# A change to a kernel

A Trainium2 kernel in raw Bass. Each change is traced through the code before it is run; then its result is given, and at the end why.

## The inputs

From the reference program:

~~~python
D_MODEL = 1024
BATCH = 1
SEQ = 512
DEPTH = 1
DEC_BATCH = 8
DEC_SEQ = 16
PAST_LEN = 512
CHUNK = 64
N_HEADS = 8
N_KV_HEADS = 2
HEAD_DIM = 64
GROUP = N_HEADS // N_KV_HEADS
ATT_WIDTH = N_HEADS * HEAD_DIM
KV_WIDTH = N_KV_HEADS * HEAD_DIM
N_IDX_HEADS = 8
IDX_DIM = 64
MAX_TOPK = 256
Q_BLOCK = 128
N_BUCKETS = 32
MAX_DISTANCE = 128
RW_HEADS = 8
RW_HEAD = 64
RW_WIDTH = RW_HEADS * RW_HEAD
DECAY_LORA = 64
AAA_LORA = 64
GATE_LORA = 128
GN_EPS = 64e-5
D_FF = 4 * D_MODEL
NORM_EPS = 1e-6
NEG = -1e30
RW_SPLITS = (RW_WIDTH, RW_WIDTH, RW_WIDTH, DECAY_LORA, AAA_LORA, GATE_LORA)
RW_COLS = sum(RW_SPLITS)
IN_SPLITS = (ATT_WIDTH, KV_WIDTH, KV_WIDTH, N_IDX_HEADS * IDX_DIM, IDX_DIM, N_IDX_HEADS,
             RW_COLS, D_MODEL, D_MODEL)
IN_COLS = sum(IN_SPLITS)
kernel_name = "dsa_rwkv7_gated_streaming_step"
_drawn_inputs = setup_inputs
def setup_inputs(seed: int = 0) -> dict:
    key = jax.random.key(seed)
    keys = iter(jax.random.split(key, 40))
    def nrm(shape, scale):
        return scale * jax.random.normal(next(keys), shape, jnp.float32)
    def unif(shape, lo, hi):
        return jax.random.uniform(next(keys), shape, jnp.float32, lo, hi)
    D = D_MODEL
    return {
        "x_prompt": nrm((BATCH, SEQ, D), 1.0),
        "x_sample": nrm((DEC_BATCH, DEC_SEQ, D), 1.0),
        "cache_k": nrm((DEPTH, DEC_BATCH, PAST_LEN, N_KV_HEADS, HEAD_DIM), 1.0),
        "cache_v": nrm((DEPTH, DEC_BATCH, PAST_LEN, N_KV_HEADS, HEAD_DIM), 1.0),
        "cache_kidx": nrm((DEPTH, DEC_BATCH, PAST_LEN, IDX_DIM), 1.0),
        "state_wkv": nrm((DEPTH, DEC_BATCH, RW_HEADS, RW_HEAD, RW_HEAD), 0.1),
        "state_shift": nrm((DEPTH, DEC_BATCH, 1, RW_COLS), 1.0),
        "rel_bias": nrm((N_BUCKETS, N_HEADS), 0.5),
        "norm1_g": 1.0 + nrm((DEPTH, D), 0.02),
        "w_in": nrm((DEPTH, D, IN_COLS), D ** -0.5),
        "w_att_out": nrm((DEPTH, ATT_WIDTH, D), ATT_WIDTH ** -0.5),
        "mu_shift": unif((DEPTH, RW_COLS), 0.0, 1.0),
        "w0": unif((DEPTH, RW_WIDTH), -6.0, 0.0),
        "w_decay_up": nrm((DEPTH, DECAY_LORA, RW_WIDTH), 0.1),
        "a0": nrm((DEPTH, RW_WIDTH), 0.1),
        "w_a_up": nrm((DEPTH, AAA_LORA, RW_WIDTH), AAA_LORA ** -0.5),
        "w_g_up": nrm((DEPTH, GATE_LORA, RW_WIDTH), GATE_LORA ** -0.5),
        "k_k": 0.85 + nrm((DEPTH, RW_WIDTH), 0.02),
        "k_a": 1.0 + nrm((DEPTH, RW_WIDTH), 0.02),
        "r_k": nrm((DEPTH, RW_HEADS, RW_HEAD), 0.1),
        "lnx_w": 1.0 + nrm((DEPTH, RW_WIDTH), 0.02),
        "lnx_b": nrm((DEPTH, RW_WIDTH), 0.01),
        "w_rw_out": nrm((DEPTH, RW_WIDTH, D), RW_WIDTH ** -0.5),
        "w_out": nrm((DEPTH, D, D), D ** -0.5),
        "norm2_g": 1.0 + nrm((DEPTH, D), 0.02),
        "w_ff1": nrm((DEPTH, D, D_FF), D ** -0.5),
        "w_ff2": nrm((DEPTH, D_FF, D), D_FF ** -0.5),
        "norm_f_g": 1.0 + nrm((D,), 0.02),
    }
def setup_inputs(seed=0):
    import zlib
    import numpy as np
    out = dict(_drawn_inputs(seed))
    spreads = {}
    factors = {'k_k': 8.388,
     'k_a': 2.899,
     'lnx_w': 8.0,
     'lnx_b': 46.39,
     'norm2_g': 3.243,
     'norm_f_g': 9.666,
     'rel_bias': 3.666}
    for name, (base, spread) in spreads.items():
        noise = np.random.default_rng([zlib.crc32(name.encode()), seed]).standard_normal(out[name].shape)
        drawn = base * np.exp(spread * noise) if base else spread * noise
        out[name] = __import__('jax').numpy.asarray(drawn.astype(out[name].dtype))
    for name, factor in factors.items():
        out[name] = (out[name] * factor).astype(out[name].dtype)
    return out
~~~

## The kernel

This version passes the check below. Parts that the changes do not touch are left out, as marked.

~~~python
from contextlib import ExitStack
import numpy as np
import concourse.bass as bass
from concourse import mybir
from concourse.alu_op_type import AluOpType as ALU
F32 = mybir.dt.float32
F32R = mybir.dt.float32r
BF16 = mybir.dt.bfloat16
ACT = mybir.ActivationFunctionType
D, SEQ, NB, DSEQ, PAST = 1024, 512, 8, 16, 512
TS = NB * DSEQ
T = SEQ + TS
# ... lines 13 to 27 left out
WIN_TILES = 25
U_GATE = 2 * WIN_TILES
U_OUT = U_GATE + 6 * KD
# ... lines 31 to 44 left out
for _n, _w in (("g1", 8), ("g2", 8), ("gf", 8), ("mu", 14), ("w0", 4), ("a0", 4), ("k_k", 4), ("k_a", 4),
               ("r_k", 4), ("lnw", 4), ("lnb", 4)):
# ... lines 47 to 65 left out
U_BRANCH = U_GATE + 4 * KD
def stream_at(u):
    if U_GATE <= u < U_BRANCH:
        c, k = divmod(u - U_GATE, 4)
        return U_GATE + 6 * c + k
    if U_BRANCH <= u < U_OUT:
        c, k = divmod(u - U_BRANCH, 2)
        return U_GATE + 6 * c + 5 - k
# ... lines 74 to 154 left out
def build(nc, dram):
# ... lines 156 to 216 left out
    kh = at("kh", W0 + 31.75, [P, T])
# ... lines 218 to 264 left out
    def v(name, i):
        return vec[:, VEC[name][0] + i:VEC[name][0] + i + 1]
    with ExitStack() as ctx:
# ... lines 268 to 296 left out
        exps_set, a_set, rkb_set, rkb_mm, prep_set, bonus_set = (
            sem("exps_set"), sem("a_set"), sem("rkb_set"), sem("rkb_mm"), sem("prep_set"), sem("bonus_set"))
# ... lines 299 to 301 left out
        inv_t_first, first_turned, inv_first = sem("inv_t_first"), sem("first_turned"), sem("inv_first")
# ... lines 303 to 335 left out
        def _(sp):
# ... lines 337 to 365 left out
            load_units(RAW, U_GATE + 4)
            sp.wait_ge(bonus_set, 4)
# ... lines 368 to 396 left out
            for u in range(U_GATE + 4, U_OUT):
                load_at(u)
                d = (u - U_GATE - 5) // 2
                if u == U_GATE + 8:
# ... lines 401 to 404 left out
                if u % 2 and 2 <= d - S_FIRST + 2 < NB:
                    load_k(d - S_FIRST + 2)
                if u % 2 and 2 <= d - S_FIRST + 1 < NB:
                    load_v(d - S_FIRST + 1)
            load_units(U_OUT, N_UNITS)
        @block.gpsimd
        def _(pool):
            nc.gpsimd.memset(ones_w[:], 1.0).then_inc(ready, 1)
            pool.wait_ge(ready, 1)
            def split(slot, landed, used, high, hi=w_hi, lo=w_lo):
                r, s = slot % RAW, slot % SPLIT
                pool.wait_ge(w_landed[r], landed)
                if used is not None:
                    pool.wait_ge(w_used, used)
                nc.gpsimd.tensor_tensor(hi[:, s, 0:LEAD], w_raw[:, r, 0:LEAD], ones_w[:], ALU.mult).then_inc(w_high, 1)
                nc.gpsimd.tensor_scalar(hi[:, s, LEAD:], w_raw[:, r, LEAD:], 1.0, 1.0, ALU.mult, ALU.mult).then_inc(w_high, 1)
                pool.wait_ge(w_high, 2 * high)
                nc.gpsimd.tensor_tensor(lo[:, s, :], w_raw[:, r, :], hi[:, s, :].bitcast(F32),
                                        ALU.subtract).then_inc(w_split, 1)
            def split_units(lo, hi):
                u = lo
                while u < hi and (u % RAW or u < RAW or hi - u < 2 * RAW):
                    split(u, 16 * (u // RAW + 1), u - SPLIT + 1 if u >= SPLIT else None, u + 1)
                    u += 1
                if u < hi:
                    with pool.Fori(u // RAW, hi // RAW) as i:
                        for r in range(RAW):
                            split(r, i * 16 + 16, i * RAW + (r - SPLIT + 1), i * RAW + (r + 1))
                    for u in range(hi // RAW * RAW, hi):
                        split(u, 16 * (u // RAW + 1), u - SPLIT + 1, u + 1)
            for u in range(SPLIT):
                split(u, 16, None, u + 1)
            for u in range(2):
                split(2 + u, 16, None, 3 + u, w_hi_2, w_lo_2)
            split_units(RAW, U_GATE + 2)
            pool.wait_ge(masks_in, 16)
            def norm_y(i):
                t = TILE_AT[i]
                y = ar[:, :, t, 1, :].rearrange("q j (p d) -> q j p d", p=2)
                rs = y_rs[:, t, :].rearrange("q (j p o) -> q j p o", j=4, o=1).to_broadcast([P, 4, 2, HD])
                pool.wait_ge(y_rs_set, i + 1)
                nc.gpsimd.tensor_tensor(y, y, rs, ALU.mult).then_inc(y_normed, 1)
            def decay_samples(n):
                new = s_all[:, 2 * n:2 * n + 2]
                decay = pc[:, :, 8 + 2 * n:10 + 2 * n].rearrange("p j (e o) -> p e j o", o=1).to_broadcast([P, 2, 4, HD])
                pool.wait_ge(s_added, n + 1)
# ... lines 451 to 457 stand in the diff
                    if n >= 2:
                        pool.wait_ge(part_mm, 2 * users[n - 2] + 2)
                    m = e_masks[:, E_MERGE + level * HD:E_MERGE + (level + 1) * HD]
                    nc.gpsimd.tensor_tensor(merge[n % 2][:], br[i % 2][:, :, 0, :], over_heads(m, NH), ALU.mult).then_inc(merge_set, 1)
                if i:
                    norm_y(i - 1)
# ... lines 464 to 474 stand in the diff
                    pool.wait_ge(gn_scaled, j + 1)
                    nc.gpsimd.tensor_tensor(y, y, tiles_p(bonus[:, j, :]), ALU.add).then_inc(gn_bonus, 1)
                    pool.wait_ge(gn_read, j + 1)
                    pool.wait_ge(gn_bonus, j + 1)
                    nc.gpsimd.tensor_tensor(y, y, tiles_p(gate_j[:]), ALU.mult).then_inc(gn_full, 1)
            split_units(U_BRANCH + 2, N_UNITS)
        @block.tensor
        def _(pe):
            mm, tr = nc.tensor.matmul, nc.tensor.transpose
            def gemm(u, out, first, last, x_hi, x_lo, k0, slot=None, each=None):
                pe.wait_ge(w_split, u + 1)
                s = u % SPLIT if slot is None else slot
                for b in range(4):
                    if each is not None:
                        sems, base_ = each
                        pe.wait_ge(sems[b % len(sems)], base_ + b // len(sems) + 1)
                    w_h, w_l = w_hi[:, s, b * P:(b + 1) * P], w_lo[:, s, b * P:(b + 1) * P]
                    for n, (w_, x_) in enumerate(((w_h, x_hi), (w_h, x_lo), (w_l, x_hi))):
                        go, end = first and b == 0 and n == 0, last and b == 3 and n == 2
                        mm(out[:, 0:CUT], w_, x_[:, k0 + b, 0:CUT], start=go, stop=end)
                        done = mm(out[:, CUT:T], w_, x_[:, k0 + b, CUT:T], start=go, stop=end)
                done.then_inc(w_used, 1)
            pe.wait_ge(mean_in, 16)
            for n, (k, sem_, count) in enumerate(((0, sum_set, 1), (2, sum_set, 2), (4, sum_set, 3), (7, sq_ready, KD))):
                pe.wait_ge(sem_, count)
                mm(wk_lo[:, 0:CUT], mean_d, sq[:, k, 0:CUT], start=n == 0, stop=n == 3)
                done = mm(wk_lo[:, CUT:T], mean_d, sq[:, k, CUT:T], start=n == 0, stop=n == 3)
            done.then_inc(sq_used, 1)
            pe.wait_ge(table_in, 16 * N_TABLE)
            mm(wk_hi[0:NH, 0:CUT], rb[:], onehot[:, 0:CUT], start=True, stop=True)
            mm(wk_hi[0:NH, CUT:LINE], rb[:], onehot[:, CUT:LINE], start=True, stop=True).then_inc(line_mm, 1)
            for n in range(5):
                mm(tile_acc[1][:, 0:CUT], mean_d, sq[:, 7, 0:CUT], start=True, stop=True)
            def first_tiles(half):
                his, los = (w_hi, w_hi_2)[half], (w_lo, w_lo_2)[half]
                pe.wait_ge(w_split, 2 * half + 2)
                for b in range(4):
                    k = 4 * half + b
                    pe.wait_ge(h_low[k % 2], k // 2 + 1)
                    for t in range(2):
                        w_h, w_l = his[:, t, b * P:(b + 1) * P], los[:, t, b * P:(b + 1) * P]
                        for n, (w_, x_) in enumerate(((w_h, h_hi), (w_h, h_lo), (w_l, h_hi))):
                            go, end = k == 0 and n == 0, k == KD - 1 and n == 2
                            mm(tile_acc[t][:, 0:CUT], w_, x_[:, k, 0:CUT], start=go, stop=end)
                            done = mm(tile_acc[t][:, CUT:T], w_, x_[:, k, CUT:T], start=go, stop=end)
                        if b == 3:
# ... lines 521 to 552 left out
            def codes(j):
                if j == 0:
                    pe.wait_ge(codes_ready, 1)
                    pe.wait_ge(ss_out, 1)
                if j >= 1:
                    pe.wait_ge(ksq_max, j)
                if j >= 2:
                    pe.wait_ge(bonus_set, j - 1)
                js = slice(j * P, (j + 1) * P)
                for cols in (slice(0, CUT), slice(CUT, T)):
                    for half, out in ((slice(0, HD), wk_lo), (slice(HD, P), wk_hi)):
                        done = mm(out[:, cols], lora[half, js], xlora[half, cols], start=True, stop=True)
                done.then_inc(codes_mm, 1)
            def key_squares(j):
                pe.wait_ge(ksq_set, j + 1)
                mm(wk_lo[:, 0:CUT], head_sum[:], e1[:, 0:CUT], start=True, stop=True)
                mm(wk_lo[:, CUT:T], head_sum[:], e1[:, CUT:T], start=True, stop=True).then_inc(ksq_mm, 1)
            def bonus_sums(j):
                pe.wait_ge(rkb_set, j + 1)
                if j + 1 < 4:
                    pe.wait_ge(rates_set, 2 * (j + 2))
                else:
                    pe.wait_ge(bonus_set, j)
                r = rx[:, j % 2, :]
                mm(wk_hi[:, 0:CUT], head_sum[:], r[:, 0:CUT], start=True, stop=True)
                mm(wk_hi[:, CUT:T], head_sum[:], r[:, CUT:T], start=True, stop=True).then_inc(rkb_mm, 1)
            first_tiles(0)
            first_tiles(1)
            for n in range(1, WIN_TILES):
                if n >= 2:
                    pe.wait_ge(*freed(n - 2))
                    gemm(2 * n, tile_acc[n % 2], True, False, h_hi, h_lo, 0)
                score_units(*SCORE_GAPS.get((n, 0), (0, 0)))
                sample_steps(*SAMPLE_GAPS.get((n, 0), (0, 0)))
                if n >= 2:
                    gemm(2 * n + 1, tile_acc[n % 2], False, True, h_hi, h_lo, 4)
                if phase(n - 1)[1] == 2 and 1 <= phase(n - 1)[0] <= 4:
                    bonus_sums(phase(n - 1)[0] - 1)
                score_units(*SCORE_GAPS.get((n, 1), (0, 0)))
                sample_steps(*SAMPLE_GAPS.get((n, 1), (0, 0)))
                if n == 1:
                    pe.wait_ge(const_in, 16 * N_CONST)
                    pe.wait_ge(*freed(0))
                    pe.wait_ge(rms_root, 1)
                    for t in range(NT):
                        done = tr(wk[:, 0, t * NH:(t + 1) * NH], wit[HD:HD + NH, t * P:(t + 1) * P], ident[HD:HD + NH, HD:HD + NH])
                    done.then_inc(wi_turned, 1)
                j, step = phase(n)
                if step == 0 and 1 <= j <= 4:
# ... lines 602 to 608 stand in the diff
                return slice(HD * c, HD * c + HB)
            def second(c):
                return slice(HD * c + HB, HD * c + HD)
            def lone(out, lhsT, rhs, start):
                return mm(out, lhsT, rhs, start=start, stop=True, skip_group_check=True)
            QUADRANTS = ((0, 0), (1, 1), (0, 1), (1, 0))
            def pe_pairs(i, which):
                t = TILE_AT[i]
                if which == 0:
                    if i:
                        pe.wait_ge(inv_set, 2 * stage(i - 1, merges(i - 1)))
                    else:
                        pe.wait_ge(*freed(WIN_TILES - 2))
                        pe.wait_ge(*freed(WIN_TILES - 1))
                        pe.wait_ge(prep_set, 4)
                bank, src = (512, bt) if which == 0 else (0, kt)
                for j in range(4):
                    for n, (c, p) in enumerate(QUADRANTS):
                        done = mm(acc[half(c), p, bank + j * P:bank + (j + 1) * P],
                                  src[half(p), j, t * P + HD * c:t * P + HD * c + HD], ar[half(p), j, t, :, half(c)],
                                  start=True, stop=True)
                        if j == 3 and n >= 2:
                            done.then_inc(pair_mm[p], 1)
            def pe_turn(i, n):
                t = TILE_AT[i]
                bank = wk[:, 2 + n // 2, :]
                for j in range(4):
                    done = tr(bank[:, j * P:(j + 1) * P], (vt, bt, kt)[n][:, j, t * P:(t + 1) * P], ident)
                done.then_inc(turn_mm, 1)
            def pe_first(i):
                for p in range(2):
                    pe.wait_ge(inv_t_first, 2 * i + p + 1)
                    for j in range(4):
                        for c in range(2):
                            done = mm(acc[half(c), p, 512 + j * HD:512 + (j + 1) * HD], invs[i % 2][half(c), p, 1, j, :],
                                      ident[half(c), half(c)], start=True, stop=True)
                    done.then_inc(first_turned, 1)
            def pe_part(i, level, p):
                n = stage(i, level)
                if level:
                    pe.wait_ge(inv_set, 2 * (n - 1) + p + 1)
                else:
                    pe.wait_ge(inv_first, 2 * i + p + 1)
                    pe.wait_ge(pair_set, 4 * i + 3 + p)
                if level == 4:
                    for j in range(4):
                        for c in range(2):
# ... lines 656 to 725 left out
                pe.wait_ge(u_set, g_sets(i) + c + 1)
                for j in range(4):
                    for p in range(2):
                        at_ = t * P + HD * p
                        done = lone(wk[half(p), 3, j * HD:(j + 1) * HD], bt[half(c), j, at_:at_ + HD], u_sb[half(c), 4 * p + j, :],
                                    False)
                done.then_inc(state_mm, 1)
            def pe_outputs(i):
                pe.wait_ge(u_set, g_sets(i + 1))
                if i:
                    pe.wait_ge(state_mm, 2 * i)
                for j in range(4):
                    for c, p in QUADRANTS:
                        done = lone(wk[half(c), p, (4 + j) * HD:(5 + j) * HD], br[i % 2][half(c), 4 * p + j, 1, :],
                                    u_sb[half(c), 4 * p + j, :], False)
                done.then_inc(y_mm, 1)
            def pe_y_turn(i, out):
                pe.wait_ge(y_normed, i + 1)
                for j in range(4):
                    done = tr(out[:, j * P:(j + 1) * P], ar[:, j, TILE_AT[i], 1, :], ident)
                done.then_inc(yt_mm, 1)
            def pe_samples_state(n):
                pe.wait_ge(s_landed, 16)
                for b in range(4 * n, 4 * n + 4):
                    for j in range(4):
                        for p in range(2):
                            out = wk[half(p), 2 + n, j * P:(j + 1) * P].rearrange("p (a t) -> p a t", a=2)[
                                :, :, b % 4 * DSEQ:(b % 4 + 1) * DSEQ]
                            done = lone(out, s_all[half(p), b, j, :], ar[half(p), j, NT - 1, :, b * DSEQ:(b + 1) * DSEQ],
                                        b % 4 == 0 and j == 0)
                done.then_inc(start_mm, 1)
            def pe_samples_new(first):
                pe.wait_ge(v_eo_set, 2)
                pe.wait_ge(u_eo_set, 2)
                if first:
                    pe.wait_ge(s_added, 2)
                else:
                    pe.wait_ge(turn_set, 3 + 2)
                for j in range(4):
                    for own in range(2):
                        for n, p in ((first, 0), (first + 1, 1), (first, 1), (first + 1, 0)):
                            out, rows = wk[half(p), 3 - n % 2, j * P:(j + 1) * P], slice(2 * DSEQ * n, 2 * DSEQ * (n + 1))
                            at_ = SEQ + HD * p
                            if own:
                                done = mm(out, kt[rows, j, at_:at_ + HD], v_eo[rows, :, j * P + HD * p:j * P + HD * p + HD],
                                          start=False, stop=True)
                            else:
# ... lines 773 to 789 stand in the diff
                    pe_samples_state(0)
                    pe.wait_ge(turn_set, 3)
                    pe_samples_state(1)
                for p in range(2):
                    pe_update(0, level, p)
            pe_from_v(0)
            pe_pairs(1, 0)
            pe.wait_ge(fv_mm, 1)
            pe.wait_ge(start_set, 2)
            for a in range(2):
                for j in range(4):
                    for p in range(2):
                        done = lone(wk[:, p, (4 * a + j) * HD:(4 * a + j + 1) * HD], from_state[:, j, a, :], ident[:, half(p)], False)
            done.then_inc(g_mm, 1)
            pe_pairs(1, 1)
            for c in range(2):
                done = pe_u(0, c)
            done.then_inc(u_mm, 1)
            pe_first(1)
            pe.wait_ge(u_set, 1)
            pe_turn(1, 0)
            for p in range(2):
                pe_part(1, 0, p)
            pe_outputs(0)
            pe_update(1, 0, 0)
            pe.wait_ge(turn_set, 4)
            pe_turn(1, 1)
            pe_update(1, 0, 1)
            for level in range(1, merges(1)):
                for p in range(2):
                    pe_part(1, level, p)
                if level in (1, 3):
                    pe_samples_new(level - 1)
                if level == 4:
                    pe.wait_ge(s_added, 3)
                    pe_turn(1, 2)
                pe_update(1, level, 0)
                pe_update(1, level, 1)
            for i in range(1, NT - 1):
                following = i + 1
                pe_from_v(i)
                pe_pairs(following, 0)
                pe_from_state(i, 0, 0)
                pe_pairs(following, 1)
                pe.wait_ge(turn_set, 3 * i + 3)
                if i == 1:
                    pe.wait_ge(s_added, NB // 2)
# ... lines 837 to 842 left out
                pe_turn(following, 0)
# ... lines 844 to 857 left out
                pe_turn(following, 1)
                pe_update(following, 1, 0)
                pe.wait_ge(state_set, 2 * i + 1)
                pe_turn(following, 2)
# ... lines 862 to 963 left out
            for d in range(STEPS):
# ... lines 965 to 972 left out
                gemm(U_GATE + 2 * d, tile_acc[1], True, False, h_hi, h_lo, 0)
# ... lines 974 to 983 left out
                gemm(U_GATE + 2 * d + 1, tile_acc[1], False, True, h_hi, h_lo, 4)
# ... lines 985 to 1054 left out
        def _(act):
# ... lines 1056 to 1086 left out
            for n in range(WIN_TILES):
# ... lines 1088 to 1118 left out
                elif n in RW_AT:
                    c = RW_ORDER[RW_AT.index(n)]
                    kind, j = c // 4, c % 4
                    if kind < 2 and j >= 2:
                        act.wait_ge(prep_set, j - 1)
                        act.wait_ge(rkb_mm, j - 1)
# ... lines 1125 to 1189 left out
                if step == 0 and 1 <= j <= 4:
                    j -= 1
                    act.wait_ge(ksq_max, j + 1)
                    do(A(kk[:], nrm[:], ACT.Abs_reciprocal_sqrt), ksq_root)
                    act.wait_ge(ksq_mm, j + 1)
                    do(A(e1[:], cum[:], ACT.Exp, scale=-DECAY_C), exps_set)
                    do.settle()
                    do(A(pc[:, j, 0:8], e1[:, HD - 1:SEQ:HD], ACT.Copy))
                    do(A(pc[:, j, 8:16], e1[:, SEQ + DSEQ - 1:T:DSEQ], ACT.Copy))
                    act.wait_ge(a_set, j + 1)
                    do(A(e0[:], cum[:], ACT.Exp, scale=DECAY_C), exps_set)
            def columns(x):
                return x.rearrange("p j c -> p (j c)")
            def act_turned(i, n):
                t = TILE_AT[i]
                act.wait_ge(turn_mm, 3 * i + n + 1)
                do(A((vt, bt, kt)[n][:, :, t * P:(t + 1) * P], wk[:, 2 + n // 2, :].rearrange("p (j c) -> p j c", j=4), ACT.Copy), turn_set)
            def act_first(i):
                for p in range(2):
                    act.wait_ge(first_turned, 2 * i + p + 1)
                    do(A(columns(invs[i % 2][:, p, 0]), acc[:, p, 512:768], ACT.Copy), inv_first)
            def act_part(i, level):
                for p in range(2):
                    act.wait_ge(part_mm, 2 * stage(i, level) + p + 1)
                    if level == 4:
                        src = acc[:, p, 0:256].rearrange("q (j d) -> q j d", j=4)[:, :, 0:HB]
                        do(A(part[:, 4 * p:4 * p + 4, 0:HB], src, ACT.Copy), part_set)
                    else:
                        do(A(columns(part[:, 4 * p:4 * p + 4, :]), acc[:, p, 0:256], ACT.Copy), part_set)
            def act_g(i, rows):
                act.wait_ge(g_mm, g_sets(i) + rows.start // HD + 1)
                do(A(g_sb[rows].rearrange("q (p j) d -> q p (j d)", p=2), wk[rows, 0:2, 0:256], ACT.Copy), g_set)
            def act_u(i, rows):
                act.wait_ge(u_mm, g_sets(i) + rows.start // HD + 1)
                do(A(columns(u_sb[rows]), wk[rows, 2, :], ACT.Copy), u_set)
            def act_y_square(i):
                t = TILE_AT[i]
                act.wait_ge(y_centred, i + 1)
                do(A(ar[:, :, t, 0, :], ar[:, :, t, 1, :], ACT.Square), y_square)
            def act_y_root(i):
                t = TILE_AT[i]
                act.wait_ge(y_var_set, i + 1)
                do(A(y_rs[:, t, :], y_var[:, t, :], ACT.Abs_reciprocal_sqrt), y_root)
            def act_y_turned(i, src):
                act.wait_ge(yt_mm, i + 1)
                do(A(ar[:, :, TILE_AT[i], 0, :], src.rearrange("p (j c) -> p j c", j=4), ACT.Copy), yt_set)
            def half_a(g):
                return slice(HD * g, HD * g + HD)
            lower, upper, every = slice(0, HD), slice(HD, P), slice(0, P)
            act_turned(0, 0)
            act_first(0)
            act_part(0, 0)
            act_turned(0, 1)
            act_part(0, 1)
            act_turned(0, 2)
            act_part(0, 2)
            for n in range(2):
                act.wait_ge(start_mm, n + 1)
                do(A(from_state[:].rearrange("p j a c -> p (j a) c")[:, :, HD * n:HD * n + HD],
                     wk[:, 2 + n, :].rearrange("p (g c) -> p g c", g=8), ACT.Copy), start_set)
            for e in range(2):
                do(A(v_eo[:, e, :].rearrange("p (j c) -> p j c", j=4), vt[:, :, SEQ:T], ACT.Copy,
                     scale=e_masks[:, E_PARITY + e:E_PARITY + e + 1]), v_eo_set)
            act_g(0, every)
            act_u(0, every)
            act_first(1)
            act_turned(1, 0)
            act_part(1, 0)
            act_turned(1, 1)
            for e in range(2):
                do(A(columns(u_eo[:, e]), columns(u_sb[:]), ACT.Copy, scale=e_masks[:, E_PARITY + e:E_PARITY + e + 1]), u_eo_set)
            for level in range(1, merges(1)):
                act_part(1, level)
                if level == 1:
                    act_y_square(0)
                if level == 3:
                    act_y_root(0)
            act_turned(1, 2)
            for i in range(1, NT - 1):
                following = i + 1
                act_g(i, lower)
                act_u(i, lower)
                act_turned(following, 0)
                act_first(following)
                act_g(i, upper)
                act_part(following, 0)
                act_u(i, upper)
                act_part(following, 1)
                act_turned(following, 1)
                act_turned(following, 2)
                act_y_turned(i - 1, wk[:, 2, :])
                act_part(following, 2)
                act_y_square(i)
                act_part(following, 3)
                act_y_root(i)
                act_part(following, 4)
            i = NT - 1
            do(A(ident_b[:], ident, ACT.Copy), rep_set)
            act_g(i, lower)
            act_u(i, lower)
            act.wait_ge(v_mm, 1)
            act.wait_ge(s_stored, 16 * NB // 2)
            do(A(v_new[:].rearrange("p b c -> p (b c)"), acc[0:DSEQ, 1, :], ACT.Copy), v_set)
# ... lines 1293 to 1299 left out
            def gate_out(d):
                c, g = divmod(d, 2)
                act.wait_ge(w_used, U_GATE + 2 * d + 2)
# ... lines 1303 to 1438 left out
        def _(dve):
# ... lines 1440 to 1507 left out
                        do.settle()
                    do(V.match_replace(out=s, in_to_replace=max8[:], in_values=s, imm_value=TAKEN))
                    if left <= 8:
                        do.settle()
                        do(V.tensor_scalar(amask[:, MASK_AT[q]:MASK_AT[q] + w], s, -1e38, -NEG, ALU.is_gt, ALU.mult), mask_set)
            def shift(n):
                c = RW_ORDER[RW_AT.index(n)]
                kind, j = c // 4, c % 4
                dst = {12: xlora[:], 13: sgd[:]}.get(c)
                if dst is None:
                    dst = (rx[:, j % 2, :], kxs[:, j % 2, :], vt[:, j, :])[kind]
                a, m = tile_acc[n % 2], v("mu", c)
                d_s = dst[:, SEQ:T].rearrange("p (b t) -> p b t", b=NB)
                a_s = a[:, SEQ:T].rearrange("p (b t) -> p b t", b=NB)
                dve.wait_ge(shifted, RW_AT.index(n) + 1)
                do(V.scalar_tensor_tensor(d_s[:, :, 0], shf[:, c, :], m, d_s[:, :, 0], ALU.mult, ALU.add))
                do(V.scalar_tensor_tensor(d_s[:, :, 1:], a_s[:, :, 0:DSEQ - 1], m, d_s[:, :, 1:], ALU.mult, ALU.add))
                do(V.scalar_tensor_tensor(dst[:, 1:SEQ], a[:, 0:SEQ - 1], m, dst[:, 1:SEQ], ALU.mult, ALU.add), freed(n))
            def tiles(x):
                return x.rearrange("p (n t) -> p n t", n=NT)
            def half_d(g):
                return slice(HD * g, HD * g + HD)
            def prep_rates(j):
                dve.wait_ge(rates_set, 2 * j + 2)
                do(V.tensor_tensor_scan(cum[:], reset[:], sgz[:], 0.0, ALU.mult, ALU.add))
                do(V.tensor_scalar(kh[:], aa[:], v("k_a", j), oka[:, j:j + 1], ALU.mult, ALU.add))
                do.settle()
                do(V.tensor_tensor(sgz[:], cum[:], sgz[:], ALU.subtract), cum_set)
                do(V.tensor_tensor(kh[:], kh[:], kxs[:, j % 2, :], ALU.mult))
            def prep_operands(j, following):
                dve.wait_ge(ksq_mm, j + 1)
                do(V.tensor_scalar(nrm[:], wk_lo[:, 0:T], 1e-24, None, ALU.max), ksq_max)
                dve.wait_ge(ksq_root, j + 1)
                do(V.tensor_tensor(nrm[:], nrm[:], kk[:], ALU.mult))
                do.settle()
                do(V.scalar_tensor_tensor(nrm[:], nrm[:], -0.5, kk[:], ALU.mult, ALU.mult))
                do.settle()
                do(V.scalar_tensor_tensor(nrm[:], nrm[:], 1.5, kk[:], ALU.add, ALU.mult))
                do.settle()
                do(V.scalar_tensor_tensor(kk[:], kxs[:, j % 2, :], v("k_k", j), nrm[:], ALU.mult, ALU.mult))
                do.settle()
                dve.wait_ge(exps_set, 3 * j + 1)
                do(V.scalar_tensor_tensor(ar[:, j, :, 0, :], tiles(kk[:]), -1.0, tiles(e0[:]), ALU.mult, ALU.mult), a_set)
                do(V.tensor_tensor(aa[:], aa[:], kk[:], ALU.mult))
                if following in RW_AT:
                    shift(following)
                dve.wait_ge(exps_set, 3 * j + 2)
# ... lines 1555 to 1564 stand in the diff
            done_rounds = 0
            for n in [TILE_K, TILE_V] + RW_AT + TILE_Q[1:]:
                scores_add(*SCORE_GAPS.get((n, 0), (0, 0)))
                if n in RW_AT and not (phase(n)[1] == 1 and phase(n)[0] >= 1):
                    shift(n)
                scores_add(*SCORE_GAPS.get((n, 1), (0, 0)))
                if n == SCORES_END:
                    dve.wait_ge(ss_sum, NB)
                    do(V.tensor_copy(score[:, MASK_AT[4] - P:], wk_lo[:, 0:LK]), ss_out)
                j, step = phase(n)
                if step == 2 and 0 <= j <= 3:
                    prep_rates(j)
                if step == 0 and 1 <= j <= 4:
                    if j >= 2:
                        prep_bonus(j - 2)
# ... lines 1580 to 1586 stand in the diff
                return x[:, t, :].rearrange("q (j p) -> q j p", j=4)
            def dve_pairs(i, n, p):
                mask = e_masks[:, E_LT + P * (i == 0):E_LT + P * (i == 0) + P]
                dst, bank = (kr, 0) if n else (br[i % 2], 512)
                dve.wait_ge(pair_mm[p], 2 * i + n + 1)
                do(V.tensor_tensor(dst[:, 4 * p:4 * p + 4].rearrange("p j a c -> p j (a c)"),
                                   acc[:, p, bank:bank + 512].rearrange("p (j c) -> p j c", j=4), over_heads(mask, 4), ALU.mult),
                   pair_set)
            def dve_first(i, p):
                first = invs[i % 2][:, p, 1]
                do(V.tensor_tensor(first, acc[:, p, 512:1024].rearrange("q (j a d) -> q j a d", j=4, a=2)[:, :, 0, :],
                                   over_heads(e_masks[:, E_PAIRT:E_PAIRT + HD], 4), ALU.mult))
                do.settle()
                do(V.tensor_tensor(first, first, over_heads(e_masks[:, E_IDENT:E_IDENT + HD], 4), ALU.add), inv_t_first)
            def dve_inverse(i, level, p):
                dve.wait_ge(update_mm, 2 * stage(i, level) + p + 1)
                if level == 4:
                    for c in range(2):
                        rows = slice(HD * c, HD * c + HB)
                        src = acc[rows, p, 768:1024].rearrange("q (j d) -> q j d", j=4)[:, :, HB:HD]
                        do(V.tensor_copy(invs[i % 2][rows, p, 1, :, HB:HD], src), inv_set if c else None)
                    return
                if level == merges(i) - 1:
                    dst, src = invs[i % 2][:, p, 1].rearrange("q j d -> q (j d)"), acc[:, p, 768:1024]
                else:
                    dst, src = invs[i % 2][:, p].rearrange("q n j d -> q (n j d)"), acc[:, p, 512:1024]
                do(V.tensor_tensor(dst, dst, src, ALU.add), inv_set)
            def dve_state(i, c):
                n = 2 * TILE_AT[i] + c
                dve.wait_ge(state_mm, n + 1)
                do(V.tensor_tensor(state[:], wk[:, 3, 0:4 * HD].rearrange("p (j d) -> p j d", j=4), state[:], ALU.add))
                do.settle()
                do(V.tensor_tensor(state[:], state[:], pc[:, :, n:n + 1].to_broadcast([P, 4, HD]), ALU.mult), state_set)
            def dve_y_centre(i):
                t = TILE_AT[i]
                y, mean = wk[:, 0:2, 256:512].rearrange("q p (j d) -> q j p d", j=4), head_stat(y_mean, t)
                dve.wait_ge(y_mm, i + 1)
                do(V.tensor_reduce(mean, y, mybir.AxisListType.X, ALU.add))
                do.settle()
                do(V.tensor_scalar(mean, mean, 1.0 / HD, None, ALU.mult))
                do.settle()
                do(V.tensor_tensor(heads(ar[:, :, t, 1, :]), y, mean.rearrange("q j (p o) -> q j p o", o=1).to_broadcast([P, 4, 2, HD]),
                                   ALU.subtract), y_centred)
            def dve_y_var(i):
                t = TILE_AT[i]
                dve.wait_ge(y_square, i + 1)
                do(V.tensor_reduce(head_stat(y_var, t), heads(ar[:, :, t, 0, :]), mybir.AxisListType.X, ALU.add))
                do.settle()
                do(V.tensor_scalar(y_var[:, t, :], y_var[:, t, :], 1.0 / HD, GN_EPS, ALU.mult, ALU.add), y_var_set)
            def dve_y_root(i):
                t = TILE_AT[i]
                rs, tmp = y_rs[:, t, :], y_tmp[:]
                dve.wait_ge(y_root, i + 1)
                do(V.tensor_tensor(tmp, y_var[:, t, :], rs, ALU.mult))
                do.settle()
                do(V.scalar_tensor_tensor(tmp, tmp, -0.5, rs, ALU.mult, ALU.mult))
                do.settle()
                do(V.scalar_tensor_tensor(rs, tmp, 1.5, rs, ALU.add, ALU.mult), y_rs_set)
            def dve_sample_states(n):
                new = s_all[:, 2 * n:2 * n + 2]
                dve.wait_ge(s_new_mm, n // 2 + 1)
                do(V.tensor_tensor(new, wk[:, 3 - n % 2, :].rearrange("p (j e d) -> p e j d", j=4, e=2), new, ALU.add), s_added)
            dve.wait_ge(masks_in, 16)
            do.settle()
            do(V.memset(state[:], 0.0), state_set)
# ... lines 1652 to 1657 stand in the diff
                for p in range(2):
                    dve_inverse(0, level, p)
            for p in range(2):
                dve_pairs(1, 0, p)
                dve_first(1, p)
            dve.wait_ge(fv_mm, 1)
            for p in range(2):
                dve_pairs(1, 1, p)
            dve_y_centre(0)
            for p in range(2):
                dve_inverse(1, 0, p)
            for p in range(2):
                dve_inverse(1, 1, p)
            dve_sample_states(0)
            dve_inverse(1, 2, 0)
            dve_sample_states(1)
            dve_inverse(1, 2, 1)
            dve_y_var(0)
            dve_inverse(1, 3, 0)
            dve_sample_states(2)
            dve_inverse(1, 3, 1)
            dve_y_root(0)
            dve_inverse(1, 4, 0)
            dve_sample_states(3)
            dve_inverse(1, 4, 1)
            for i in range(1, NT - 1):
                following = i + 1
                dve.wait_ge(y_mm, i)
                for p in range(2):
                    dve_pairs(following, 0, p)
                    dve_first(following, p)
                dve.wait_ge(fv_mm, i + 1)
                for p in range(2):
                    dve_pairs(following, 1, p)
                dve_state(i, 0)
                dve_inverse(following, 0, 0)
                dve_state(i, 1)
                dve_inverse(following, 0, 1)
                dve_y_centre(i)
                dve_inverse(following, 1, 0)
                dve_inverse(following, 1, 1)
                dve_inverse(following, 2, 0)
                dve_inverse(following, 2, 1)
                dve_y_var(i)
                dve_inverse(following, 3, 0)
                dve_inverse(following, 3, 1)
                dve_y_root(i)
# ... lines 1705 to 1822 left out
def lay_out(i):
# ... lines 1824 to 1851 left out
    vec = np.concatenate([col(i[n]) for n in ("norm1_g", "norm2_g", "norm_f_g", "mu_shift", "w0", "a0", "k_k", "k_a", "r_k",
# ... lines 1853 to 1901 left out
~~~

## The check

Each version is built for the chip and then run in the instruction-level simulator with its race detector on. The run must end, and the outputs must be finite and agree with the reference within bounds. A version can fail by a data race, a semaphore race, a deadlock, NaN or inf, wrong values, a read of memory that it has not written, or a refusal by the build. The simulator fills memory that was never written with NaN and refuses most reads of bytes that still belong to an earlier tile. The race detector takes semaphore waits and drains, with what follows from them, as order. Queue order serves between TensorE's matmuls and transposes, except in the row-tile case below; on another engine it does not order a compute instruction's write after an earlier compute instruction's read, whatever the distance. It also counts as data races, when nothing orders them, two engines on one PSUM bank and 32-partition quadrant, reads included; two matmuls from different row tiles of one tiling mode into one bank and quadrant; and two Pool instructions in which different Q7 cores both read or both write the same 16 partitions, the cores being counted from each operand's start partition. A wait on an engine's compute instruction covers its earlier compute instructions. Most reads of SBUF or PSUM bytes last written under another tensor's name are refused, padding included.

## Change 1, to the kernel above

~~~diff
--- before.py
+++ after.py
@@ -451,7 +451,10 @@
                 nc.gpsimd.tensor_tensor(new, new, decay, ALU.mult).then_inc(s_new_set, 1)
             users = []
             for i in range(NT):
+                if i == 0:
+                    pool.wait_ge(rkb_mm, 4)
                 pool.wait_ge(pair_set, 4 * i + 2)
+                pool.wait_ge(inv_t_first, 2 * i + 2)
                 for level in range(min(merges(i), 4)):
                     n = merge_at(i, level)
                     users.append(stage(i, level))
@@ -464,11 +467,12 @@
                 if i == 1:
                     for n in range(NB // 2):
                         decay_samples(n)
+            split_units(U_GATE + 2, U_GATE + 3)
             norm_y(NT - 1)
             def tiles_p(x):
                 return x.rearrange("p (n t) -> p n t", n=NT)
             for d in range(STEPS):
-                split_units(U_GATE + 2 * d + 2, U_GATE + 2 * d + 4)
+                split_units(U_GATE + 2 * d + (2 if d else 3), U_GATE + 2 * d + 4)
                 if d in NORM_AT:
                     j = NORM_AT[d]
                     y = ar[:, j, :, 0, :]
@@ -602,7 +606,6 @@
                     key_squares(j - 1)
                 if step == 1 and 0 <= j <= 3:
                     codes(j)
-            bonus_sums(3)
             def half(n):
                 return slice(HD * n, HD * n + HD)
             def first(c):
@@ -773,17 +776,18 @@
                                 done = mm(out, bt[rows, j, at_:at_ + HD], u_eo[rows, :, 4 * p + j, :], start=True, stop=False)
                 done.then_inc(s_new_mm, 1)
             pe_pairs(0, 0)
+            bonus_sums(3)
             pe_pairs(0, 1)
-            pe.wait_ge(bonus_set, 4)
-            pe_turn(0, 0)
             pe_first(0)
             for level in range(merges(0)):
                 for p in range(2):
                     pe_part(0, level, p)
                 if level == 0:
+                    pe.wait_ge(bonus_set, 4)
+                    pe_turn(0, 0)
+                if level == 1:
                     pe.wait_ge(turn_set, 1)
                     pe_turn(0, 1)
-                if level == 1:
                     pe_turn(0, 2)
                 if level == 2:
                     pe.wait_ge(turn_set, 2)
@@ -1555,10 +1559,13 @@
                 r = rx[:, j % 2, :]
                 do(V.tensor_tensor(ar[:, j, :, 1, :], tiles(r), tiles(e1[:]), ALU.mult))
                 do.settle()
-                do(V.scalar_tensor_tensor(r, r, v("r_k", j), kh[:], ALU.mult, ALU.mult), rkb_set)
+                if j < 3:
+                    do(V.scalar_tensor_tensor(r, r, v("r_k", j), kh[:], ALU.mult, ALU.mult), rkb_set)
                 dve.wait_ge(exps_set, 3 * j + 3)
                 do(V.tensor_tensor(bt[:, j, :], aa[:], e0[:], ALU.mult))
                 do(V.tensor_tensor(kt[:, j, :], kh[:], e0[:], ALU.mult), prep_set)
+                if j == 3:
+                    do(V.scalar_tensor_tensor(r, r, v("r_k", j), kh[:], ALU.mult, ALU.mult), rkb_set)
             def prep_bonus(j):
                 dve.wait_ge(rkb_mm, j + 1)
                 do(V.tensor_tensor(bonus[:, j, :], vt[:, j, :], wk_hi[:, 0:T], ALU.mult), bonus_set)
@@ -1580,7 +1587,6 @@
                     prep_operands(j - 1, n + 1)
                 topk_rounds(done_rounds, ROUNDS.get(n, 0))
                 done_rounds += ROUNDS.get(n, 0)
-            prep_bonus(3)
             def heads(x):
                 return x.rearrange("q j (p d) -> q j p d", p=2)
             def head_stat(x, t):
@@ -1652,6 +1658,7 @@
             for p in range(2):
                 dve_pairs(0, 0, p)
                 dve_first(0, p)
+            prep_bonus(3)
             for p in range(2):
                 dve_pairs(0, 1, p)
             for level in range(merges(0)):
~~~

### Trace

1. The diff, hunk by hunk.
- Pool, merge loop: adds `pool.wait_ge(rkb_mm, 4)` for i=0 and `pool.wait_ge(inv_t_first, 2 * i + 2)` for each i, before the `merge` writes.
- Pool, gates: unit U_GATE + 2 = 52 is split before `norm_y(NT - 1)`; the d=0 range then starts at 53.
- PE: removes `bonus_sums(3)` after the tile loop. It reads `rx[:, 1, :]` and `head_sum`, writes `wk_hi`, and increments `rkb_mm`.
- PE: `bonus_sums(3)` reappears between `pe_pairs(0, 0)` and `pe_pairs(0, 1)`. `pe_turn(0, 0)` with its `bonus_set` wait moves into the level loop after the level 0 parts, and `pe_turn(0, 1)` moves to level 1 beside `pe_turn(0, 2)`.
- DVE `prep_operands`: for j=3 the `rkb_set` product is issued after `kt`.
- DVE: `prep_bonus(3)` moves from before the chunk code to after the `dve_pairs(0, 0, p)` / `dve_first(0, p)` loop.

2. Pool's new waits. For i=0 the targets are `rkb_mm` 4 and `inv_t_first` 2. The printed increments are one per `bonus_sums(j)`, j=0..3, and one per `dve_first(i, p)`, so 4 and 2 are exact totals. For i=1 the target is 4, and for the last i it is 2 per chunk so far. Can the rkb wait close a circle? PE issues `bonus_sums(3)` before anything that could need a merge, and `bonus_sums(3)` waits only on `rkb_set` 4 and `bonus_set` 3. No circle arises here.

3. Pool's split order. The split of unit 52 waits on `w_landed`; SP's `load_units(RAW, U_GATE + 4)` precedes its `bonus_set` wait, so unit 52 is loaded. It also waits `w_used` at u - SPLIT + 1. The value of SPLIT and the PE lines between the last chunk and `gemm(U_GATE, ...)` are left out, so whether PE needs `norm_y(NT - 1)` before freeing that slot cannot be settled. The unit ranges do meet: 52..53, then 53..54 at d=0, then 54 on at d=1, with none missed or repeated.

4. DVE, j=3. The old order put `rkb_set` between the `ar` product and `bt`. The new one reads `r` and `kh` after `kt`, and neither is overwritten by the `bt` or `kt` instruction shown. `do.settle()` after the `ar` product still precedes the in-place write of `r`. The count of `rkb_set` still reaches 4. `prep_set` 4 now comes before `rkb_set` 4, so `pe_pairs(0, 0)` may start sooner, and `bonus_sums(3)` keeps its own `pe.wait_ge(rkb_set, j + 1)`.

5. PE, `bonus_sums(3)` after `pe_pairs(0, 0)`. Its j=3 branch waits `bonus_set` 3, set by `prep_bonus(2)`, which the DVE loop calls when j is 4 and step is 0, ahead of `prep_operands(3)`. It writes `wk_hi`, while `pe_pairs` writes `acc`. DVE then does `dve_pairs(0, 0, p)`, `dve_first(0, p)`, and `prep_bonus(3)` waiting `rkb_mm` 4. PE reaches that increment without needing those DVE steps. Whether `br[0]` or `invs[0]` lies over `rx` or another operand that `bonus_sums(3)` still reads depends on address lines left out.

6. PE, `pe_first(0)`. It waits `inv_t_first` 1 and 2, which `dve_first(0, 0)` and `dve_first(0, 1)` set before DVE's `rkb_mm` wait. `pe_first` then writes `acc[.., 512:768]` and increments `first_turned` to 1 and 2. The DVE reads of that bank precede those `inv_t_first` increments, so a wait on them covers the earlier `dve_pairs(0, 0, p)` reads. PE goes on to the level loop.

7. PE, level 0, p=0: `pe_part(0, 0, 0)`. With level 0 it takes the else branch: `pe.wait_ge(inv_first, 2 * i + p + 1)`, that is `inv_first` >= 1, then `pair_set` >= 3. Who raises `inv_first`? The printed writer is `act_first`: `do(A(columns(invs[i % 2][:, p, 0]), acc[:, p, 512:768], ACT.Copy), inv_first)`. So PE needs ACT to execute `act_first(0)`.

8. ACT's order is untouched by the diff. Its chunk code opens with `act_turned(0, 0)`, then `act_first(0)`, then `act_part(0, 0)`. `act_turned(0, 0)` begins with `act.wait_ge(turn_mm, 3 * i + n + 1)`, that is `turn_mm` >= 1. The only printed increment of `turn_mm` is the last line of `pe_turn`, `done.then_inc(turn_mm, 1)`.

9. Where is the first `pe_turn` now? In the old code `pe_turn(0, 0)` stood before `pe_first(0)`, so `turn_mm` reached 1 before PE asked for `inv_first`. Now it is under `if level == 0:`, after `for p in range(2): pe_part(0, level, p)`. Its `bonus_set` 4 wait would be met by DVE, but PE does not get that far.

10. Could ACT pass by another route? The Trainium skill's page on PSUM states that the ScalarE queue is strict FIFO, and each engine has one instruction stream, so `act_first(0)` cannot overtake a blocked `act_turned(0, 0)`. On PE only an LDWEIGHTS may be pulled ahead; matmuls stay in program order, and a semaphore wait in the stream holds the later `pe_turn`. No other printed ACT or DVE line raises `inv_first` or `turn_mm`; `inv_t_first` and `inv_set` are different semaphores.

11. The state at the stop: PE waits for `inv_first` 1 with `turn_mm` at 0, and ACT waits for `turn_mm` 1 with `first_turned` at 2 and `inv_first` at 0. Pool can issue merges as `pair_set` and `inv_t_first` arrive. DVE completes `prep_bonus(3)` and `dve_pairs(0, 1, p)`, then waits for `update_mm`, which follows PE's blocked part. No engine outside the pair can release either wait.

12. Remaining places. Under level 1, `turn_set` 1 before `pe_turn(0, 1)` protects bank 2 from ACT's read of the first turn. `pe_turn(0, 2)` writes bank 3, which `wk_hi` used, and `bonus_set` 4 earlier in PE order covers DVE's read. ACT's order `act_part(0, 0)`, `act_turned(0, 1)`, `act_part(0, 1)`, `act_turned(0, 2)` would fit these later turns; only the first turn is out of step.

13. Weighing. The circle of steps 7 to 9 is met on every schedule, since both waits sit in program order on their own engines. The overlay question of step 5 and the slot question of step 3 rest on unseen lines, and step 3's comes later. The forecast is that PE and ACT block each other at chunk 0, level 0, and the run does not end.

Verdict before the run: it deadlocks (chance of passing: 3 in 100).

### Result

The version deadlocked.

~~~text
DeadlockException: Deadlock detected!
simulate(): machine quiescent with 30 timeline(s) still parked — deadlock:
  core 0 I-10135: parked on SemWait { wait: SyncWait { sync_type: semaphore, id: 172, ant_name: Some("update_mm"), wait_mode: sem_ge_imm, wait_value: Some(1), wait_reg: None }, receive_overhead_ns: 7 }
  core 0 I-2376: parked on SemWait { wait: SyncWait { sync_type: semaphore, id: 169, ant_name: Some("inv_first"), wait_mode: sem_ge_imm, wait_value: Some(1), wait_reg: None }, receive_overhead_ns: 12 }
  core 0 I-241: parked on SemWait { wait: SyncWait { sync_type: semaphore, id: 199, ant_name: Some("s_new_set"), wait_mode: sem_ge_imm, wait_value: Some(1), wait_reg: None }, receive_overhead_ns: 0 }
  core 0 I-527: parked on SemWait { wait: SyncWait { sync_type: semaphore, id: 170, ant_name: Some("part_mm"), wait_mode: sem_ge_imm, wait_value: Some(2), wait_reg: None }, receive_overhead_ns: 35 }
[cut]
~~~

## Trying a fix

Steps 7 to 9 found it: `inv_first` 1 is PE's wait in `pe_part(0, 0, 0)`, `update_mm` 1 is DVE's in `dve_inverse(0, 0, 0)`, and `s_new_set` 1 is later work. The message is cut before ACT's `turn_mm`. ACT must run `act_first(0)` before `act_turned(0, 0)`.

~~~diff
--- before.py
+++ after.py
@@ -1241,7 +1241,7 @@
                 return slice(HD * g, HD * g + HD)
             lower, upper, every = slice(0, HD), slice(HD, P), slice(0, P)
-            act_turned(0, 0)
             act_first(0)
             act_part(0, 0)
+            act_turned(0, 0)
             act_turned(0, 1)
             act_part(0, 1)
~~~

ACT now follows PE's order: first, level 0 parts, turn 0, then turn 1 at level 1, so the circle opens with all totals unchanged. `act_part(0, 0)` stays behind `prep_bonus(3)` through `pair_set` 3. `act_first(0)` loses its order after that product, which matters only if `invs[0]` overlies its operands. The larger risk is a race hidden so far: early DVE writes of `br[0]`, `invs[0]` or `state` over `rx`, whose addresses are left out. Chance of passing: 79 in 100.

The patched version passed the check.

The run confirms that the ACT swap opens the circle and that no fault showed behind it in the simulator; the patched version was not run on a chip. It cures the fault, adds no wait and keeps the whole change. "which matters only if `invs[0]` overlies its operands" is too narrow: the product's result `bonus[:, 3, :]` counts too. The forecast's overlay risk was a guess at left-out addresses. `act_turned(0, 1)` still stands ahead of `act_part(0, 1)`, harmlessly.

## Why change 1 failed

The rule, from the code and the Trainium skill's PSUM page on the strict FIFO of the ScalarE queue, is that later work of an engine cannot pass its blocked wait. Before the change the same ACT order was safe because `pe_turn(0, 0)` stood before `pe_first(0)`, so PE had issued the turn before it asked for `inv_first`. A chip would hang too.

The trace in hindsight. Steps 7 to 9 decided it and hold, with step 10 excluding a detour. Steps 3 and 5 rested on left-out lines and said so. Step 12's "bank 3, which `wk_hi` used" rests on the unprinted layout of `wk_hi`. The patched version keeps the reordered unit 52 split and the later `bonus_sums(3)`, and the simulator passed both together; that settles the doubts of steps 3 and 5 for the check, not for the chip. It also ran step 12's order of the later turns, which fitted: PE issues `pe_turn(0, 1)` before `pe_update(0, 1, p)`, and the turn waits for nothing that `act_part(0, 1)` sets, so ACT may take `act_turned(0, 1)` first. Step 11 leaves out that Pool stops as well: `part_mm` 2 in the message fits its wait `pool.wait_ge(part_mm, 2 * users[n - 2] + 2)` at `n` 2, so only the first two merges can be issued. That wait too hangs on PE's blocked part, so the circle stays as told.

To carry over. When a change moves a producer on one engine past a wait, list the semaphore it increments, find that semaphore's waiter on the other engine, and check whether the increment the moved-past wait needs stands behind that waiter in its queue.
